# A change to a kernel

A Trainium2 kernel in Tile. Each change is traced through the code before it is run; then its result is given, and at the end why.

## The inputs

From the reference program:

~~~python
D_MODEL = 1024
BATCH = 1
SEQ = 256
DEPTH = 2
N_MEM = 256
HEAD_DIM = 64
MIX_WIDTH = 3 * D_MODEL // 4
MIX_HEADS = MIX_WIDTH // HEAD_DIM
MEM_WIDTH = D_MODEL - MIX_WIDTH
MEM_HEADS = 4
MEM_HEAD_DIM = MEM_WIDTH // MEM_HEADS
DECAY_LORA = 64
AAA_LORA = 64
GATE_LORA = 128
LORA_TOTAL = DECAY_LORA + AAA_LORA + GATE_LORA
RWKV_COLS = 3 * MIX_WIDTH + LORA_TOTAL
CHUNK = 128
GMLP_GROUPS = MIX_HEADS
D_FF = 11 * D_MODEL // 4
N_EXPERTS = 8
TOP_K = 2
N_A = (DEPTH + 1) // 2
N_B = DEPTH // 2
RMS_EPS = 1e-6
GN_EPS = 64e-5
LN_EPS = 1e-5
kernel_name = "hybrid_rwkv7_gmlp_memxattn_moe"
_drawn_inputs = setup_inputs
def setup_inputs(seed: int = 0) -> dict:
    key = jax.random.key(seed)
    ks = iter(jax.random.split(key, 40))
    nrm = lambda shape, scale: jax.random.normal(next(ks), shape, jnp.float32) * scale
    gain = lambda shape: 1.0 + nrm(shape, 0.02)
    d = D_MODEL
    return {
        "x": nrm((BATCH, SEQ, d), 1.0),
        "mem": nrm((BATCH, N_MEM, d), 1.0),
        "mem_norm_g": gain((d,)),
        "norm1_g": gain((DEPTH, d)),
        "w_kv_mem": nrm((DEPTH, d, 2 * MEM_WIDTH), d ** -0.5),
        "w_out": nrm((DEPTH, d, d), d ** -0.5),
        "norm2_g": gain((DEPTH, d)),
        "rwkv_w_in": nrm((N_A, d, RWKV_COLS + MEM_WIDTH), d ** -0.5),
        "rwkv_mu": jax.random.uniform(next(ks), (N_A, RWKV_COLS), jnp.float32, 0.0, 1.0),
        "rwkv_w0": jax.random.uniform(next(ks), (N_A, MIX_WIDTH), jnp.float32, -5.0, -0.5),
        "rwkv_w2": nrm((N_A, DECAY_LORA, MIX_WIDTH), 0.5 * DECAY_LORA ** -0.5),
        "rwkv_a0": nrm((N_A, MIX_WIDTH), 0.1),
        "rwkv_a2": nrm((N_A, AAA_LORA, MIX_WIDTH), AAA_LORA ** -0.5),
        "rwkv_g2": nrm((N_A, GATE_LORA, MIX_WIDTH), GATE_LORA ** -0.5),
        "rwkv_k_k": 0.85 + nrm((N_A, MIX_WIDTH), 0.05),
        "rwkv_k_a": 1.0 + nrm((N_A, MIX_WIDTH), 0.05),
        "rwkv_r_k": nrm((N_A, MIX_HEADS, HEAD_DIM), 0.1),
        "rwkv_lnx_w": gain((N_A, MIX_WIDTH)),
        "rwkv_lnx_b": nrm((N_A, MIX_WIDTH), 0.02),
        "ffn_w_gu": nrm((N_A, d, 2 * D_FF), d ** -0.5),
        "ffn_w_down": nrm((N_A, D_FF, d), D_FF ** -0.5),
        "gmlp_w_in": nrm((N_B, d, 2 * MIX_WIDTH + MEM_WIDTH), d ** -0.5),
        "gmlp_v_ln_g": gain((N_B, MIX_WIDTH)),
        "gmlp_v_ln_b": nrm((N_B, MIX_WIDTH), 0.02),
        "gmlp_w_s": nrm((N_B, GMLP_GROUPS, CHUNK, CHUNK), 0.5 * CHUNK ** -0.5),
        "gmlp_b_s": 1.0 + nrm((N_B, GMLP_GROUPS, CHUNK), 0.02),
        "moe_router": nrm((N_B, d, N_EXPERTS), d ** -0.5),
        "moe_w_gu": nrm((N_B, N_EXPERTS, d, 2 * D_FF), d ** -0.5),
        "moe_w_down": nrm((N_B, N_EXPERTS, D_FF, d), D_FF ** -0.5),
        "final_norm_g": gain((d,)),
    }
def setup_inputs(seed=0):
    import zlib
    import numpy as np
    out = dict(_drawn_inputs(seed))
    spreads = {}
    factors = {'mem_norm_g': 3.955,
     'gmlp_v_ln_g': 78.681,
     'gmlp_v_ln_b': 64.0,
     'final_norm_g': 25.167,
     'rwkv_lnx_w': 9.791,
     'rwkv_lnx_b': 9.857,
     'gmlp_b_s': 24.333,
     'norm2_g': 4.217}
    for name, (base, spread) in spreads.items():
        noise = np.random.default_rng([zlib.crc32(name.encode()), seed]).standard_normal(out[name].shape)
        drawn = base * np.exp(spread * noise) if base else spread * noise
        out[name] = __import__('jax').numpy.asarray(drawn.astype(out[name].dtype))
    for name, factor in factors.items():
        out[name] = (out[name] * factor).astype(out[name].dtype)
    return out
~~~

## The kernel

This version passes the check below. Parts that the changes do not touch are left out, as marked.

~~~python
import math
from contextlib import ExitStack
import concourse.bass as bass
import concourse.tile as tile
from concourse import mybir
from concourse._compat import with_exitstack
F32 = mybir.dt.float32
F32R = mybir.dt.float32r
I32 = mybir.dt.int32
U32 = mybir.dt.uint32
AF = mybir.ActivationFunctionType
ALU = mybir.AluOpType
AX = mybir.AxisListType
PSUM = bass.MemoryType.PSUM
D = 1024
T = 256
KD = D // 128
MIX = 768
NB = MIX // 128
DFF = 2816
KF = DFF // 128
NE = 8
CH = 64
NC = T // CH
NM = NB * NC
# ... lines 26 to 35 left out
        self.ap, self.at, at = ap, {}, 0
# ... lines 37 to 54 left out
def trunk(ctx: ExitStack, tc: tile.TileContext, a: dict, out: bass.AP, dbg=None, full=True):
# ... lines 56 to 59 left out
    ctx.enter_context(tc.manual_schedule(engines={mybir.EngineType.SP}))
    const = ctx.enter_context(tc.tile_pool(name="const", bufs=1))
    small = ctx.enter_context(tc.tile_pool(name="small", bufs=2))
    ps0 = ExitStack()
    md = ctx.enter_context(tc.tile_pool(name="md", bufs=1))
    sqp = ps0.enter_context(tc.tile_pool(name="sqp", bufs=5))
    psA = ps0.enter_context(tc.tile_pool(name="psA", bufs=2, space=PSUM))
    psB = ps0.enter_context(tc.tile_pool(name="psB", bufs=2, space=PSUM))
    psC = ps0.enter_context(tc.tile_pool(name="psC", bufs=3, space=PSUM))
# ... lines 69 to 72 left out
    mm_bank = lambda: bank(psB, "mm")
    acc_bank = lambda: bank(psC, "acc")
    sum_bank = lambda: bank(psD, "sum")
    def mm(o, l, r, start, stop, loose=False):
        pe.matmul(o, l, r, start=start, stop=stop, skip_group_check=loose)
    f256 = lambda name: sqp.tile([128, T], F32, name=name, tag="f256")
    f512 = lambda name: sqp.tile([128, 2, T], F32, name=name, tag="f512", bufs=3)
    flat = lambda t: t.rearrange("p a b -> p (a b)")
    pair = lambda p: p.rearrange("p (a t) -> p a t", a=2)
# ... lines 82 to 95 left out
    class Stream:
# ... lines 97 to 100 left out
        def fetch(self, src):
            n1, n2 = src.shape[1], src.shape[2]
# ... lines 103 to 113 left out
        def fetch_cols(self, w, c0, n):
            if self.early:
                return self.early.pop(0)
            return [self.fetch(v) for v in w.cols(c0, n)]
        def part(self, v):
            n1, n2 = v.shape[1], v.shape[2]
# ... lines 120 to 127 left out
        def blocks(self, w, c0, n):
            vs = self.fetch_cols(w, c0, n)
            kk = vs[0].shape[1]
            width = min(n, max(128, self.size // kk))
            step = self.size // width
            for c in range(0, n, width):
                parts = [self.part(v[:, k:k + step, c:c + width]) for v in vs for k in range(0, kk, step)]
                for j in range(0, width, 128):
                    yield [[part[i][:, k, j:j + 128] for part in parts for k in range(step)] for i in range(2)]
# ... lines 137 to 165 left out
    def lin_cm(o, w, x):
        for k in range(KD):
            mm(o, w[0][k], x[0][k], k == 0, False)
            mm(o, w[1][k], x[0][k], False, False)
            mm(o, w[0][k], x[1][k], False, k == KD - 1)
    def lin_tm(o, w, x, t0, more=False):
        for k in range(KD):
# ... lines 173 to 175 left out
            mm(o, xh, w[1][k], False, k == KD - 1, more)
    def banks_cm(ws_, w, c0, n, x, piece=512, between=False):
        p = None
        pieces = (ws_.blocks(w, c, min(piece, c0 + n - c)) for c in range(c0, c0 + n, piece))
        for j, u in enumerate(u for blocks_ in pieces for u in blocks_):
            if j % 2 == 0:
                p = lin_bank()
            lin_cm(p[:, (j % 2) * T:(j % 2) * T + T], u, x)
            if j % 2 == 1:
                yield p
            elif between:
                yield None
    def ahead(items):
        items = iter(items)
        now = next(items)
        for after in items:
            yield now
            now = after
        yield now
    blocks = lambda t: [t[:, k, :] for k in range(t.shape[1])]
    def split(hi, lo, src, scale=None):
        if scale is None:
            act.activation(hi, src, AF.Copy)
            dve.tensor_tensor(lo, src, hi.bitcast(F32), op=ALU.subtract)
        else:
            act.activation(hi, src, AF.Copy, scale=scale)
            dve.scalar_tensor_tensor(lo, src, scale, hi.bitcast(F32), op0=ALU.mult, op1=ALU.subtract)
    def rstd_of(pool_, ss, n, eps, name):
        r = pool_.tile(list(ss.shape), F32, name=name, tag=name)
        dve.tensor_scalar(r, ss, 1.0 / n, eps, op0=ALU.mult, op1=ALU.add)
# ... lines 206 to 208 left out
    def new_n(pl):
        return (blocks(pl.tile([128, KD, T], F32R, name="nh", tag="nh")),
                blocks(pl.tile([128, KD, T], F32R, name="nl", tag="nl")))
    w0stack = ExitStack()
    raw0 = raw_buffer(w0stack, "raw0", 2048)
    ws = Stream(w0stack, "0", 512, [raw0], 4, "left")
    rl = w0stack.enter_context(tc.tile_pool(name="rl", bufs=1))
    bstack = ExitStack()
    rb = bstack.enter_context(tc.tile_pool(name="rb", bufs=1))
    astack = ExitStack()
    ra = astack.enter_context(tc.tile_pool(name="ra", bufs=1))
    ws.raws.append(lambda: ra.tile([128, NM * 2 * CH], F32, name="rawa", tag="ba"))
    x_tm = md.tile([128, 2, D], F32, name="x_tm", tag="x2")
    x_n = rb.tile([128, 2, D], F32, name="x_n", tag="vT")
    m_tm = md.tile([128, 2, D], F32, name="m_tm", tag="kv")
    scr = rl.tile([128, 2, D], F32, name="scr", tag="BK0")
    for c in range(2):
        sp.dma_start(x_tm[:, c, :], a["x"][0, c * 128:c * 128 + 128, :])
    rows = [("mem_norm_g", a["mem_norm_g"], 8), ("norm1_g", a["norm1_g"], 16),
            ("rwkv_mu", a["rwkv_mu"], 20), ("rwkv_w0", a["rwkv_w0"], 6), ("rwkv_a0", a["rwkv_a0"], 6),
            ("rwkv_k_k", a["rwkv_k_k"], 6), ("rwkv_k_a", a["rwkv_k_a"], 6), ("rwkv_r_k", a["rwkv_r_k"], 6),
            ("rwkv_lnx_w", a["rwkv_lnx_w"], 6), ("rwkv_lnx_b", a["rwkv_lnx_b"], 6), ("norm2_g", a["norm2_g"], 16)]
    ngain, nrows = 24, sum(n for _, _, n in rows)
    early = rl.tile([128, 2048], F32, name="early", tag="rawb")
    w2a2, cmask = early[:, :MIX], early[:, MIX:MIX + T]
    grow, prow = early[:ngain, 1024:1152], early[:nrows - ngain, 1152:1280]
    col = {}
    at = 0
    for i, (name, ap, n) in enumerate(rows):
# ... lines 238 to 243 left out
    wr = const.tile([128, KD, NE], F32, name="wr")
    pool.dma_start(wr, a["moe_router"][0].rearrange("(k p) e -> p k e", p=128))
    g2 = rb.tile([128, MIX], F32, name="g2")
    pool.dma_start(g2, a["rwkv_g2"][0])
    KT, VM = [], []
    pcol = const.tile([128, nrows], F32, name="pcol")
    P = lambda name, b: pcol[:, col[name] + b:col[name] + b + 1]
    omu = const.tile([128, 20], F32, name="omu")
    oka = const.tile([128, 6], F32, name="oka")
    def rms(src, scr, both):
        ss = small.tile([128, 2], F32, name="ss", tag="ss")
        act.activation(scr[:, 0, :], src[:, 0, :], AF.Square, accum_out=ss[:, 0:1])
        if both:
# ... lines 257 to 261 left out
    def turned(src, k, mm_bank):
        p = pair(mm_bank())
# ... lines 264 to 267 left out
    def normed(src, r, scaled, gain, n, mm_bank):
        for c in range(2):
            dve.tensor_scalar(scaled[:, c, :], src[:, c, :], r[:, c:c + 1], None, op0=ALU.mult)
        for k in range(0, KD, 2):
            p = turned(scaled, k, mm_bank)
            for i in range(2):
                if len(n) == 1:
                    act.activation(n[0][k + i], p[:, i, :], AF.Copy, scale=P(gain[0], gain[1] + k + i))
                else:
                    split(n[0][k + i], n[1][k + i], p[:, i, :], P(gain[0], gain[1] + k + i))
    class Norm:
        def __init__(self, gain, n):
            self.gain, self.n = gain, n
        def add(self, k, src):
            split(self.n[0][k], self.n[1][k], src, P(self.gain[0], self.gain[1] + k))
        def squares(self, k, total):
            sq = f512("sqn") if k else total
            act.activation(sq, xT[:, k:k + 2, :], AF.Square)
            if k:
                dve.tensor_tensor(total, total, sq, op=ALU.add)
            if k == KD - 2:
                self.p = mm_bank()
# ... lines 290 to 292 left out
        def scale(self, pl, ss=None):
            r = rstd_of(small, self.p[:, 0:2] if ss is None else ss, D, 1e-6, "rs")
            p = mm_bank()
            for c in range(2):
                pe.transpose(p[:, c * 128:c * 128 + 128], r[:, c:c + 1].to_broadcast([128, 128]), ident)
            rows_ = pl.tile([128, T], F32, name="rows")
            act.activation(rows_, p[:, :T], AF.Copy)
            return r, rows_[:, None, :].to_broadcast([128, 2, T])
    def mem_kv(ws_, i, mh):
        for p in banks_cm(ws_, laid("w_kv_mem", i), 0, 256, mh, 256):
            act.activation(flat(KT[i]), p, AF.Copy)
        yield
        w = ws.cols(laid("w_kv_mem", i), 256, 256)
        p = pair(lin_bank())
        for m in range(2):
            lin_tm(p[:, m, :], w, mh, m * 128)
        act.activation(VM[i], p, AF.Copy)
    def mem_attn(i, qT, hi, lo, bank, sum_bank, tile, pr, together):
        st = small.tile([128, 4, 2, 3], F32, name="st", tag="st")
        prs, po = {}, [None]
        def scores(h):
            half = slice(64 * (h % 2), 64 * (h % 2) + 64)
            prs[h] = pr(h)
            p = pair(bank())
            for c in range(2):
                mm(p[:, c, :], qT[half, h // 2, c * 128:c * 128 + 128], KT[i][half, h // 2, :], True, True)
            dve.tensor_reduce(st[:, h, :, 0], p, axis=AX.X, op=ALU.max)
            dve.tensor_scalar(st[:, h, :, 0], st[:, h, :, 0], -0.125, None, op0=ALU.mult)
            for c in range(2):
                act.activation(prs[h][:, c, :], p[:, c, :], AF.Exp, bias=st[:, h, c, 0:1], scale=0.125,
# ... lines 323 to 328 left out
        def values(h):
# ... lines 330 to 332 left out
            p = pair(bank())
# ... lines 334 to 337 left out
            act.activation(pT, p, AF.Copy)
# ... lines 339 to 342 left out
        for f, h in ([(f, h) for f in (scores, values) for h in range(4)] if together else
                     [(f, h) for h in range(4) for f in (scores, values)]):
            f(h)
            yield
    def some(pieces, n):
        for _ in range(n):
            next(pieces, None)
    preload(AF.Sqrt)
    p = acc_bank()
    for _ in range(14):
        mm(p[:, :128], ones, ones, True, True)
    pg = mm_bank()
    pe.transpose(pg[:, :ngain], grow, ident[:ngain, :ngain])
    dve.tensor_copy(pcol[:, :ngain], pg[:, :ngain])
    n1f = ra.tile([128, KD, T], F32, name="n1f", tag="kr")
    normed(x_tm, rms(x_tm, scr, True), x_n, ("norm1_g", 0), [blocks(n1f)], mm_bank)
    bones = const.tile([128, 128], F32, name="bones")
    pool.memset(bones, 0.0)
    pool.memset(bones[0:64, 0:64], 1.0)
    pool.memset(bones[64:128, 64:128], 1.0)
    cent = rl.tile([128, 128], F32, name="cent")
    dve.scalar_tensor_tensor(cent, bones, -1.0 / 64, ident, op0=ALU.mult, op1=ALU.add)
    gmask = rl.tile([128, 128], F32, name="gmask")
    for s in range(2):
        h = slice(64 * s, 64 * s + 64)
        dve.tensor_scalar(gmask[h, 0:64], jp[h, 64 * s:64 * s + 64], 0.0, None, op0=ALU.is_gt)
        dve.tensor_scalar(gmask[h, 64:128], jp[h, 64 * s:64 * s + 64], 0.0, None, op0=ALU.is_ge)
    pool.memset(cmask, 1.0)
    pool.memset(cmask[:, 0:T:CH], 0.0)
    pg = mm_bank()
    pe.transpose(pg[:, :nrows - ngain], prow, ident[:nrows - ngain, :nrows - ngain])
    dve.tensor_copy(pcol[:, ngain:], pg[:, :nrows - ngain])
    dve.tensor_scalar(omu, pcol[:, col["rwkv_mu"]:col["rwkv_mu"] + 20], -1.0, 1.0, op0=ALU.mult, op1=ALU.add)
    dve.tensor_scalar(oka, pcol[:, col["rwkv_k_a"]:col["rwkv_k_a"] + 6], -1.0, 1.0, op0=ALU.mult, op1=ALU.add)
    dve.tensor_tensor(wr, wr, pcol[:, col["norm2_g"] + KD:col["norm2_g"] + 2 * KD, None].to_broadcast([128, KD, NE]),
                      op=ALU.mult)
    w_in = laid("rwkv_w_in", 0)
    def lerp(dst, ps, j):
        act.activation(dst, ps, AF.Copy, scale=omu[:, j:j + 1])
        dve.scalar_tensor_tensor(dst[:, 1:], ps[:, :T - 1], P("rwkv_mu", j), dst[:, 1:], op0=ALU.mult, op1=ALU.add)
    n1 = []
    def split_n1():
        n1.extend(md.tile([128, KD, T], F32R, name=n, tag=n) for n in ("nh", "nl"))
        for k in range(0, KD, 2):
# ... lines 387 to 411 stand in the diff
                if done:
                    done(p)
                yield p
            return products()
        return begin
    def mem_keys(i):
        def begin():
            us = list(ws.blocks(laid("w_kv_mem", i), 0, 256))
            def products():
                p = lin_bank()
                for j in range(2):
                    lin_cm(p[:, j * T:j * T + T], us[j], mh)
                    if j == 0:
                        yield None
                act.activation(flat(KT[i]), p, AF.Copy)
                yield p
            return products()
        return begin
    def mem_values(i):
        def begin():
            w = ws.cols(laid("w_kv_mem", i), 256, 256)
            def products():
                p = pair(lin_bank())
                for m in range(2):
                    lin_tm(p[:, m, :], w, mh, m * 128)
                    if m == 0:
                        yield None
                act.activation(VM[i], p, AF.Copy)
                yield p
# ... lines 441 to 443 left out
    def mem_rows():
        def begin():
            def turns():
                mh.extend(new_n(md))
                for c in range(2):
                    dve.tensor_scalar(m_tm[:, c, :], m_tm[:, c, :], rm[:, c:c + 1], None, op0=ALU.mult)
                for k in range(0, KD, 2):
                    p = turned(m_tm, k, lin_bank)
                    for i in range(2):
                        split(mh[0][k + i], mh[1][k + i], p[:, i, :], P("mem_norm_g", k + i))
                    if k == KD - 2:
                        kv = md.tile([128, 8, T], F32, name="kv", tag="kv")
                        for i in range(2):
                            KT.append(kv[:, 4 * i:4 * i + 2, :])
                            VM.append(kv[:, 4 * i + 2:4 * i + 4, :])
                    yield None
            return turns()
        return begin
    rawb = lambda: rl.tile([128, 2048], F32, name="rawb", tag="rawb")
    def values_of(i):
        def done(p):
            for j in range(2):
# ... lines 466 to 474 stand in the diff
    lora = rb.tile([128, 2, T], F32, name="lora")
    p = whole_bank()
    for c in range(2):
        sp.dma_start(m_tm[:, c, :], a["mem"][0, c * 128:c * 128 + 128, :])
    for j in range(2):
        lerp(lora[:, j, :], p[:, j * T:(j + 1) * T], 18 + j)
    act.activation(lora[0:64, 0, :], lora[0:64, 0, :], AF.Tanh)
    act.activation(lora[:, 1, :], lora[:, 1, :], AF.Sigmoid)
    pack = ra.tile([128, 4, NB, T], F32, name="pack", tag="pack")
    cum, PD, av, am = [pack[:, i] for i in range(4)]
    for b in range(0, NB, 2):
        p, pa = mm_bank(), acc_bank()
        for j in range(2):
            c = slice((b + j) * 128, (b + j) * 128 + 128)
            mm(p[:, j * T:j * T + T], w2a2[0:64, c], lora[0:64, 0, :], True, True)
            mm(pa[:, j * T:j * T + T], w2a2[64:128, c], lora[64:128, 0, :], True, True)
        for j in range(2):
            sg = f256("sg")
            act.activation(sg, p[:, j * T:j * T + T], AF.Sigmoid, bias=P("rwkv_w0", b + j))
            act.activation(av[:, b + j, :], pa[:, j * T:j * T + T], AF.Sigmoid, bias=P("rwkv_a0", b + j))
            dve.tensor_tensor_scan(cum[:, b + j, :], cmask, sg, 0.0, op0=ALU.mult, op1=ALU.add)
            dve.tensor_scalar(am[:, b + j, :], av[:, b + j, :], P("rwkv_k_a", b + j), oka[:, b + j:b + j + 1],
                              op0=ALU.mult, op1=ALU.add)
    act.activation(PD, cum, AF.Exp, scale=-EM)
    PC = rb.tile([128, NB, NC], F32, name="PC")
    pool.tensor_copy(PC, PD.rearrange("p b (c j) -> p b c j", c=NC)[:, :, :, CH - 1])
    act.activation(cum, cum, AF.Exp, scale=EM)
    dve.tensor_tensor(am, am, cum, op=ALU.mult)
    dve.tensor_tensor(av, av, cum, op=ALU.mult)
    AR = rb.tile([128, NB, NC, 2, CH], F32, name="AR")
    BKs = [rl.tile([128, n, NC, 3, CH], F32, name="BK", tag=f"BK{i}") for i, n in enumerate((4, 2))]
    BK = [t[:, b] for t in BKs for b in range(t.shape[1])]
    bv = rb.tile([128, NB, T], F32, name="bv")
    c4 = lambda t, b: t[:, b, :].rearrange("p (c j) -> p c j", c=NC)
    sel2 = bones[:, 0:128:64]
    def per_head(o, r, n):
        ex = f512("ex")
        act.activation(flat(ex)[:, :128 * n].rearrange("p (h d) -> p h d", d=64),
                       r[:, :, None].to_broadcast([128, 2 * n, 64]), AF.Copy)
        for j in range(n):
            pe.transpose(o[:, j, :], flat(ex)[:, 128 * j:128 * j + 128], ident)
    kstack = ExitStack()
    kp = kstack.enter_context(tc.tile_pool(name="kp", bufs=2))
    for i in range(3):
        p = whole_bank()
        pn = acc_bank()
        nk = small.tile([128, 2, 2, 2], F32, name="nk", tag="nk")
        kT = kp.tile([128, 2, T], F32, name="kT", tag="kT")
        for j in range(2):
            b = 2 * i + j
            lerp(kT[:, j, :], p[:, j * T:(j + 1) * T], 6 + b)
            sq = f256("sqk")
            act.activation(sq, kT[:, j, :], AF.Square, scale=P("rwkv_k_k", b))
            for c in range(2):
                mm(pn[:, 4 * j + 2 * c:4 * j + 2 * c + 2], sq[:, c * 128:c * 128 + 128], sel2, True, True)
        nk_ = nk.rearrange("p a b c -> p (a b c)")
        dve.tensor_scalar(nk_, pn[:, :8], 1e-24, None, op0=ALU.max)
        act.activation(nk_, nk_, AF.Sqrt)
        dve.reciprocal(nk_, nk_)
        p = mm_bank()
        per_head(p.rearrange("p (n t) -> p n t", n=4), nk_, 4)
        for j in range(2):
            b = 2 * i + j
            kk = f256("kk")
            dve.scalar_tensor_tensor(kk, kT[:, j, :], P("rwkv_k_k", b), p[:, j * T:j * T + T],
                                     op0=ALU.mult, op1=ALU.mult)
            kk = kk.rearrange("p (c j) -> p c j", c=NC)
            dve.scalar_tensor_tensor(AR[:, b, :, 0, 1:], kk[:, :, 1:], -1.0, c4(PD, b)[:, :, :CH - 1],
                                     op0=ALU.mult, op1=ALU.mult)
            act.activation(AR[:, b, :, 0, 0], kk[:, :, 0], AF.Copy, scale=-1.0)
            dve.tensor_tensor(BK[b][:, :, 0, :], kk, c4(av, b), op=ALU.mult)
# ... lines 546 to 553 stand in the diff
    rat = astack.enter_context(tc.tile_pool(name="rat", bufs=1))
    TT = rat.tile([128, NM, CH], F32, name="TT")
    W = rat.tile([128, NB, NC, CH], F32, name="W")
    sstack = ExitStack()
    rs_ = sstack.enter_context(tc.tile_pool(name="rs", bufs=1))
    banks2 = lambda: [acc_bank().rearrange("p (m c) -> p m c", c=32) for _ in range(2)]
    ND = rs_.tile([128, 32, 32], F32, name="ND", tag="ND")
    GM = flat(W.rearrange("p b c j -> p (b c) j"))[:, :NM * 32].rearrange("p (m i) -> p m i", i=32)
    top16 = rs_.tile([128, 1], F32, name="top16")
    pool.memset(ND[:, NM:], 0.0)
    pool.memset(GM[:, :, 0:16], 0.0)
    pool.memset(top16, 0.0)
    for r in range(0, 128, 32):
        pool.memset(top16[r:r + 16], 1.0)
    NL = rs_.tile([128, 32, 32], F32, name="NL", tag="NL")
    TL = TT.rearrange("p m i -> p (m i)")[:, :1024].rearrange("p (i j) -> p i j", i=32)
    prod = rs_.tile([128, 512], F32, name="prod", tag="prod")
    pool.memset(TL, 0.0)
    pool.memset(flat(TL)[:, 0:1024:33], 1.0)
    pn = banks2()
    for b in range(NB):
        for c in range(NC):
            m = b * NC + c
            for s, q, r in quads:
                h, k = halves[s], slice(32 * q, 32 * q + 32)
                mm(pn[m // 16][r, m % 16, :], BK[b][h, c, 0, k], AR[h, b, c, 0, k], True, True)
    for p, (m0, m1) in zip(pn, runs):
        act.activation(ND[:, m0:m1], p[:, :m1 - m0], AF.Copy)
        act.activation(GM[:, m0:m1, 16:32], p[:, :m1 - m0, 16:32], AF.Copy, scale=top16)
    dve.transpose(NL, ND.rearrange("p m i -> p i m"))
    def sub(t, off, dims):
        base = t[:, 0, 0:1]
        return bass.AP(tensor=base.tensor, offset=base.offset + off, ap=[list(base.ap[0])] + dims)
    for i in range(1, 16):
        pr = prod[:, :2 * i * i].rearrange("p (q c j) -> p q c j", q=2, c=i)
        dve.tensor_tensor(pr, sub(TL, 0, [[528, 2], [1, i], [32, i]]), sub(NL, 32 * i, [[528, 2], [0, i], [1, i]]),
                          op=ALU.mult)
        dve.tensor_reduce(sub(TL, 32 * i, [[528, 2], [1, i]]), pr, axis=AX.X, op=ALU.add)
    T32 = rs_.tile([128, 32, 32], F32, name="T32", tag="NL")
    T32t = rs_.tile([128, 32, 32], F32, name="T32t", tag="ND")
    dve.transpose(T32.rearrange("p m j -> p j m"), TL.rearrange("p i j -> p j i"))
    dve.transpose(T32t.rearrange("p m i -> p i m"), TL)
# ... lines 596 to 628 stand in the diff
        for c in range(NC):
            for s in range(2):
# ... lines 631 to 652 stand in the diff
        for s in range(2):
            h = halves[s]
            p = mm_bank().rearrange("p (m d) -> p m d", d=CH)
            for i in range(2):
                for c in range(NC):
                    pe.transpose(p[:, i * NC + c, :], flat(BK[b + i][h, c, s:s + 2, :]), ident[h, h])
            act.activation(BKt[:, s, b * NC:(b + 2) * NC, :], p, AF.Copy)
    for j in (32, 0):
        act.activation(TT[:, :, j:j + 32], T32t[:, :NM], AF.Copy)
    for s in range(2):
        pool.memset(TT[64 * s + 32:64 * s + 64, :, 0:32], 0.0)
    pz = banks2()
    for m in range(NM):
        for s in range(2):
            lo_, hi_ = slice(64 * s, 64 * s + 32), slice(64 * s + 32, 64 * s + 64)
            mm(pz[m // 16][hi_, m % 16, :], G[lo_, s, m, 32:64], T32[lo_, m, :], True, True)
    Z2 = rs_.tile([128, NM, 32], F32, name="Z2", tag="Z")
    for p, (m0, m1) in zip(pz, runs):
        act.activation(Z2[32:64, m0:m1], p[32:64, :m1 - m0], AF.Copy)
        dve.tensor_copy(Z2[96:128, m0:m1], p[96:128, :m1 - m0])
    for c in range(1, NC):
        p = mm_bank().rearrange("p (b v) -> p b v", v=CH)
        for b in range(NB):
            for h in halves:
                mm(p[h, b, :], AR[h, b, c, 0, :], ident[h, h], True, True)
        act.activation(AR[:, :, c, 0, :], p[:, :NB, :], AF.Copy)
    pz = banks2()
    for m in range(NM):
        for s in range(2):
            lo_, hi_ = slice(64 * s, 64 * s + 32), slice(64 * s + 32, 64 * s + 64)
            mm(pz[m // 16][lo_, m % 16, :], Z2[hi_, m, :], TT[hi_, m, 32:64], True, True)
    for p, (m0, m1) in zip(pz, runs):
        act.activation(TT[0:32, m0:m1, 32:64], p[0:32, :m1 - m0], AF.Copy)
        dve.tensor_copy(TT[64:96, m0:m1, 32:64], p[64:96, :m1 - m0])
    dbg("TT", TT.rearrange("p a b -> p (a b)"))
    some(flow, 1)
    VU = ra.tile([128, 2, NM, CH], F32, name="VU", tag="kr")
    slot = lambda s, c: (c + 1) % NC if s else c
    for b in range(NB):
        p = mm_bank().rearrange("p (w d) -> p w d", w=4)
        for w in range(4):
            f = (w + 3) % 4
# ... lines 695 to 700 stand in the diff
        for b in range(NB):
            for s in range(2):
# ... lines 703 to 708 stand in the diff
    dve.tensor_tensor(eye2, ident[:, 0:64], ident[:, 64:128], op=ALU.add)
# ... lines 710 to 717 stand in the diff
                mm(p[h, b, :], TT[h, b * NC + c, :], AR[h, b, c, 0, :], True, True)
            for b, s, h in heads:
                mm(pt[h, b, :], AR[h, b, c, 0, :], TT[h, b * NC + c, :], True, True)
            dve.tensor_copy(Q[:, c::NC, :], p[:, :NB, :])
            act.activation(QT[:, c::NC, :], pt[:, :NB, :], AF.Copy)
        p = state(acc_bank)
        for b, s, h in heads:
            mm(p[h, b, :], TT[h, b * NC + c, :], W[h, b, c, :], True, True)
        act.activation(VU[0:64, 0, slot(0, c)::NC, :], p[0:64, :NB, :], AF.Copy)
        dve.tensor_copy(VU[64:128, 1, slot(1, c)::NC, :], p[64:128, :NB, :])
        if 0 < c < NC - 1:
            p = state(mm_bank)
# ... lines 730 to 747 stand in the diff
    mx = [blocks(mg[:, i]) + blocks(mo[i]) for i in range(2)]
    def ys(c):
        p = mm_bank().rearrange("p (b v) -> p b v", v=CH)
        pairs = [(b, s) for b in range(NB) for s in range(2)]
        for b, s in pairs:
            mm(p[halves[s], b, :], VU[:, s, b * NC + slot(s, c), :], G[:, s, b * NC + c, 64:128], b == 0,
               c == 0 and b == NB - 1, True)
        for b, s in pairs if c else ():
            h = halves[s]
            mm(p[h, b, :], S[(c - 1) % 3][h, b, :], AR[h, b, c, 1, :], False, b == NB - 1, True)
        act.activation(yT[:, :, c * CH:(c + 1) * CH], p[:, :NB, :], AF.Copy)
        act.activation(W[:, :, c], p[:, :NB, :], AF.Square)
    def group_norm(c0):
        t = slice(c0 * CH, c0 * CH + 128)
        p = sum_bank()
        for b in range(NB):
            mm(p[:, 2 * b:2 * b + 2], W[:, b, c0:c0 + 2, :].rearrange("p c v -> p (c v)"), sel2, True, True)
        rg = rstd_of(small, p[:, :2 * NB], 64, 64e-5, "rg")
        yield
        for b in range(0, NB, 3):
            p = mm_bank().rearrange("p (b t) -> p b t", b=4)
# ... lines 769 to 771 left out
            dve.tensor_tensor(y, y, gl[:, b:b + 3, t], op=ALU.mult)
            dve.tensor_tensor(y, y, bv[:, b:b + 3, t], op=ALU.add)
            split(mg[:, 0, b:b + 3, t], mg[:, 1, b:b + 3, t], y)
    def state_of(c):
        p = state(acc_bank)
        for b, s, h in heads:
            mm(p[h, b, :], BKt[:, s, b * NC + c, :], VU[:, s, b * NC + slot(s, c), :], b == 0, c == 0 and b == NB - 1, True)
        for b, s, h in heads if c else ():
            mm(p[h, b, :], AR[h, b, c, 0, :], S[c - 1][h, b, :], False, b == NB - 1, True)
        dve.tensor_tensor(S[c], p[:, :NB, :], PC[:, :, c, None].to_broadcast([128, NB, CH]), op=ALU.mult)
    def add_state(c):
        p = state(acc_bank)
        for b, s, h in heads:
            mm(p[h, b, :], QT[h, b * NC + c, :], S[c - 1][h, b, :], True, True)
        for s in range(2):
            u = VU[halves[s], s, slot(s, c)::NC, :]
            dve.tensor_tensor(u, p[halves[s], :NB, :], u, op=ALU.add)
    pr = ra.tile([128, 6, 2, T], F32, name="pr", tag="ba")
    attn = mem_attn(0, qT, blocks(mo[0]), blocks(mo[1]), acc_bank, sum_bank, lambda h: pr[:, 4 + h % 2], lambda h: pr[:, h], True)
# ... lines 791 to 804 stand in the diff
    ssx = small.tile([128, 2, 4], F32, name="ssx")
    def mixed():
        for c0 in range(0, D, 256):
            w = ws.cols(laid("w_out", 0), c0, 256)
            p = pair(lin_bank())
            for c in range(2):
                lin_tm(p[:, c, :], w, mx, c * 128)
            x = x_tm[:, :, c0:c0 + 256]
            dve.tensor_tensor(x, p, x, op=ALU.add)
            for c in range(2):
                act.activation(f256("sqx"), x[:, c, :], AF.Square, accum_out=ssx[:, c, c0 // 256:c0 // 256 + 1])
            yield c0 // 128
    early = [ws.fetch_cols(laid("w_out", 0), c0, 256) for c0 in (0, 256)]
    astack.close()
    bstack.close()
    raws1 = [raw_buffer(ctx, f"raw1{i}", 2048, "right") for i in range(6)][::-1]
    ws.raws = raws1
    early += [ws.fetch_cols(laid("w_out", 0), c0, 256) for c0 in (512, 768)]
    ws.early = early
    ws1 = Stream(ctx, "1", 1024, raws1, 4, "right")
    xp = ctx.enter_context(tc.tile_pool(name="xp", bufs=1, side="right"))
    xT = xp.tile([128, KD, T], F32, name="xT", tag="xT")
    n2 = new_n(md)
    nrm = Norm(("norm2_g", 0), n2)
    for k in ahead(mixed()):
        p = turned(x_tm, k, mm_bank)
        act.activation(xT[:, k:k + 2, :], p, AF.Copy)
        for i in range(2):
            nrm.add(k + i, p[:, i, :])
    ss = small.tile([128, 2], F32, name="ss", tag="ss")
    dve.tensor_reduce(ss, ssx, axis=AX.X, op=ALU.add)
    dbg("x_mix0", xT.rearrange("p a b -> p (a b)"))
    w0stack.close()
    ws = ws1
    fstack = ExitStack()
    fp = fstack.enter_context(tc.tile_pool(name="ffn", bufs=1))
    _, rn = nrm.scale(fp, ss)
    hh = fp.tile([128, KF, T], F32R, name="hh")
    hl = fp.tile([128, KF, T], F32R, name="hl")
    for i in range(0, KF, 4):
        n = min(4, KF - i)
        sil = [f512("sil") for _ in range(n // 2)]
        for part in range(2):
            for j, p in enumerate(banks_cm(ws, laid("ffn_w_gu", 0), part * DFF + 128 * i, 128 * n, n2)):
                if part == 0:
                    dve.tensor_tensor(sil[j], pair(p), rn, op=ALU.mult)
                    act.activation(sil[j], sil[j], AF.Silu)
                else:
                    up = f512("up")
                    dve.tensor_tensor(up, pair(p), rn, op=ALU.mult)
# ... lines 855 to 857 left out
    pd = [pair(acc_bank()) for _ in range(3)] + [pair(sum_bank())]
    n1 = new_n(md)
    nrm = Norm(("norm1_g", 8), n1)
    for i, n in [(i, min(4, KF - i)) for i in range(0, KF, 4)]:
        end = i + n == KF
        wd = [(i + j, w) for j, w in enumerate(ws.rows(laid("ffn_w_down", 0), i, n))]
        for o, k, (lh, ll) in ([(o, k, w) for o in range(KD) for k, w in wd] if end else
                               [(o, k, w) for k, w in wd for o in range(KD)]):
# ... lines 866 to 870 left out
            if k == KF - 1 and o % 2:
                dve.tensor_tensor(xT[:, o - 1:o + 1, :], pd[o // 2], xT[:, o - 1:o + 1, :], op=ALU.add)
                for j in (o - 1, o):
                    nrm.add(j, xT[:, j, :])
    total = fp.tile([128, 2, T], F32, name="total")
    for o in range(0, KD, 2):
# ... lines 877 to 879 left out
    ws.raws += [raw_buffer(ctx, f"raw2{i}", 2048, "right") for i in range(4)]
    mr = ctx.enter_context(tc.tile_pool(name="mr", bufs=1, side="right"))
    before = mr.tile([128, 128], F32, name="before")
    dve.tensor_scalar(before, jp, 0.0, None, op0=ALU.is_gt)
# ... lines 884 to 887 left out
    gstack = ExitStack()
    gp = gstack.enter_context(tc.tile_pool(name="gm", bufs=1))
    lng = gp.tile([128, MIX], F32, name="lng")
    lnb = gp.tile([128, MIX], F32, name="lnb")
    wsr = gp.tile([128, 12, 128], F32, name="wsr", tag="mgh")
    vg = gp.tile([128, 2, MIX], F32, name="vg", tag="vg")
# ... lines 894 to 900 left out
    pool.dma_start(lng, bc(a["gmlp_v_ln_g"], MIX))
    pool.dma_start(lnb, bc(a["gmlp_v_ln_b"], MIX))
# ... lines 903 to 906 left out
    rc_, rn = nrm.scale(gp)
    w_in = laid("gmlp_w_in", 0)
    qT = gp.tile([128, 2, T], F32, name="qT1")
    for p in banks_cm(ws, w_in, 2 * MIX, 256, n1):
        dve.tensor_tensor(qT, pair(p), rn, op=ALU.mult)
    mo = [[], []]
    pr = md.tile([128, 4, 2, T], F32, name="pr", tag="x2")
    attn = mem_attn(1, qT, mo[0], mo[1], mm_bank, sum_bank, lambda h: f512("pT"), lambda h: pr[:, h], True)
    some(attn, 4)
    for f, n in ((0, 512), (512, 256)):
        w = ws.cols(w_in, MIX + f, n)
        for c in range(2):
            p = lin_bank()
            lin_tm(p[:, :n], w, n1, c * 128)
            act.activation(vg[:, c, f:f + n], p[:, :n], AF.Gelu, scale=rc_[:, c:c + 1])
    for g in range(0, 12, 4):
        p = mm_bank().rearrange("p (g t) -> p g t", g=4)
        for i in range(4):
            pe.transpose(p[:, i, :], wsr[:, g + i, :], ident)
        dve.tensor_tensor(wsT[:, g:g + 4, :], p, upto[:, None, :].to_broadcast([128, 4, 128]), op=ALU.mult)
# ... lines 927 to 933 left out
    for c in range(2):
        dve.tensor_scalar(vg[:, c, :], vg[:, c, :], mv[:, c, 0:1], rv[:, c:c + 1], op0=ALU.subtract, op1=ALU.mult)
        dve.tensor_tensor(vg[:, c, :], vg[:, c, :], lng, op=ALU.mult)
        dve.tensor_tensor(vg[:, c, :], vg[:, c, :], lnb, op=ALU.add)
    mg = [gp.tile([128, NB, T], F32R, name="mgh", tag="mgh"), mgl]
    for i, (n, g) in enumerate((("oh1", "lng"), ("ol1", "lnb"))):
        mo[i] += blocks(gp.tile([128, 2, T], F32R, name=n, tag=g))
    mx = [blocks(mg[i]) + mo[i] for i in range(2)]
    def spatial(b, u):
        p = acc_bank().rearrange("p (b c t) -> p b c t", b=2, c=2)
# ... lines 944 to 949 left out
        for i in range(2):
            dve.tensor_tensor(t[:, i, :].rearrange("p (c t) -> p c t", c=2), p[:, i, :, :],
                              bs[:, b + i, None, :].to_broadcast([128, 2, 128]), op=ALU.add)
# ... lines 953 to 955 left out
    for f, n in ((0, 512), (512, 256)):
        for p in banks_cm(ws, w_in, f, n, n1):
            u = f512("u")
            dve.tensor_tensor(u, pair(p), rn, op=ALU.mult)
            act.activation(u, u, AF.Gelu)
            some(attn, 2)
# ... lines 962 to 969 left out
    B3 = lambda t: t[:, :, None].to_broadcast([128, 2, NE])
# ... lines 971 to 976 left out
    def slots(e0, base):
        dm = mr.tile([128, 2, 2, 128], F32R, name="dm", tag="dm")
        at = pos[:, :, e0:e0 + 2]
        if base:
            at = me.tile([128, 2, 2], F32, name="at", tag="at", bufs=1)
            dve.tensor_scalar(at, pos[:, :, e0:e0 + 2], -float(base), None, op0=ALU.add)
# ... lines 983 to 987 left out
    def routes(then):
# ... lines 989 to 995 left out
        dve.tensor_tensor(sel, oh[0], oh[1], op=ALU.add)
        pl = acc_bank()
# ... lines 998 to 1008 left out
    def gates():
        ss = small.tile([128, 2], F32, name="ssm", tag="ss")
        dve.tensor_reduce(ss, ssq, axis=AX.X, op=ALU.add)
# ... lines 1012 to 1014 left out
        for c in range(2):
            act.activation(vv[:, c, 0:1], vv[:, c, 0:1], AF.Exp, scale=r[:, c:c + 1])
        dve.tensor_scalar(vv[:, :, 1], vv[:, :, 0], 1.0, None, op0=ALU.add)
# ... lines 1018 to 1046 left out
    held = None
# ... lines 1048 to 1082 left out
    psM = ctx.enter_context(tc.tile_pool(name="psM", bufs=2, space=PSUM))
    psG = ctx.enter_context(tc.tile_pool(name="psG", bufs=4, space=PSUM))
    gu_bank = lambda: bank(psG, "gu")
    mm_bank = lambda: bank(psM, "mm")
    y_bank = lambda: bank(psY, "py")
    me = ctx.enter_context(tc.tile_pool(name="me", bufs=2))
    mo = ctx.enter_context(tc.tile_pool(name="mo", bufs=1))
# ... lines 1090 to 1117 left out
    def gate_up(x, rs, hh, hl, step, at):
        for f in range(0, DFF, 512):
            n = min(512, DFF - f)
            ps = [gu_bank()[:, :n] for _ in range(2)]
# ... lines 1122 to 1133 left out
    def down(hh, hl, gw, step, at, last):
        py = [y_bank() for _ in range(2)]
# ... lines 1136 to 1149 left out
        yt = mo.tile([128, 2, 2, 512], F32R, name="ys", tag="ys")
        ys = [[yt[:, o, i] for i in range(2)] for o in range(2)]
# ... lines 1152 to 1195 left out
    def experts(base, feed):
        ahead_ = []
        def at(i, f, front=False):
# ... lines 1199 to 1211 left out
        for e in range(NE):
# ... lines 1213 to 1224 left out
            ys = down(hh, hl, gw[:, 0:1], step, at, last if e == NE - 1 else None)
# ... lines 1226 to 1265 left out
~~~

## The check

Each version is built for the chip and then run in the instruction-level simulator with its race detector on. The run must end, and the outputs must be finite and agree with the reference within bounds. A version can fail by a data race, a semaphore race, a deadlock, NaN or inf, wrong values, a read of memory that it has not written, or a refusal by the build. The simulator fills memory that was never written with NaN and refuses most reads of bytes that still belong to an earlier tile. Tile gives a tile its slot at its first write; tiles of one tag take their slots in the order in which the code first writes them, while other ready work may be reordered; a deadlock over slots is found when the kernel is built.

## Change 1, to the kernel above

~~~diff
--- before.py
+++ after.py
@@ -387,25 +387,18 @@
             act.activation(n1[0][:, k:k + 2], n1f[:, k:k + 2], AF.Copy)
             dve.tensor_tensor(n1[1][:, k:k + 2], n1f[:, k:k + 2], n1[0][:, k:k + 2].bitcast(F32), op=ALU.subtract)
         n1[:] = [blocks(t) for t in n1]
-    def project(c0, whole, done=None):
+    def project(c0, done=None):
         def begin():
             if c0 == MIX + 256:
                 ws.raws.append(rawb)
             elif c0 == 2 * MIX:
                 ws.raws = [raw0, rawb]
-            if not whole:
-                if not n1:
-                    split_n1()
-                us = list(ws.blocks(w_in, c0, 256))
-            else:
-                v = ws.fetch_cols(w_in, c0, 256)[0]
+            v = ws.fetch_cols(w_in, c0, 256)[0]
             def products():
                 p = lin_bank()
                 for j in range(2):
                     o = p[:, j * T:j * T + T]
-                    if not whole:
-                        lin_cm(o, us[j], n1)
-                    for k in range(KD if whole else 0):
+                    for k in range(KD):
                         mm(o, v[:, k, j * 128:j * 128 + 128], n1f[:, k, :], k == 0, k == KD - 1)
                     if j == 0:
                         yield None
@@ -466,9 +459,9 @@
                 lerp(vT[:, 2 * i + j, :T], p[:, j * T:(j + 1) * T], 12 + 2 * i + j)
             act.activation(vT[:, 2 * i:2 * i + 2, T:], vT[:, 2 * i:2 * i + 2, 0:CH], AF.Copy)
         return done
-    todo = [project(2304, True)] + [project(MIX + 256 * i, i < 2) for i in range(3)] + [project(256 * i, False) for i in range(3)]
-    todo += [project(2 * MIX + 256 * i, False, values_of(i)) for i in range(3)]
-    todo += [project(2560, False, lambda p: act.activation(flat(qT), p, AF.Copy)), mem_rows()]
+    todo = [project(2304)] + [project(MIX + 256 * i) for i in range(3)] + [project(256 * i) for i in range(3)]
+    todo += [project(2 * MIX + 256 * i, values_of(i)) for i in range(3)]
+    todo += [project(2560, lambda p: act.activation(flat(qT), p, AF.Copy)), mem_rows()]
     todo += [f(i) for i in range(2) for f in (mem_keys, mem_values)]
     flow = (p for units in ahead(begin() for begin in todo) for p in units)
     whole_bank = lambda: next(p for p in flow if p is not None)
@@ -546,8 +539,6 @@
             dve.tensor_tensor(BK[b][:, :, 1, :], c4(kT, j), c4(am, b), op=ALU.mult)
             act.activation(BK[b][:, :, 2, :], BK[b][:, :, 0, :], AF.Copy)
     kstack.close()
-    order = ExitStack()
-    order.enter_context(tc.manual_schedule(engines={mybir.EngineType.PE}))
     halves = [slice(0, 64), slice(64, 128)]
     quads = [(s, q, slice(64 * s + 32 * q, 64 * s + 32 * q + 32)) for s in range(2) for q in range(2)]
     runs = ((0, 16), (16, NM))
@@ -596,33 +587,24 @@
     rm = rms(m_tm, bv.rearrange("p b t -> p (b t)")[:, None, :D].to_broadcast([128, 2, D]), False)
     vT = rb.tile([128, NB, T + CH], F32, name="vT")
     qT = rb.tile([128, 2, T], F32, name="qT")
-    def bonus(i, ts):
-        def f():
-            pb = mm_bank()
-            for j in range(2):
-                mm(pb[:, j * T:j * T + T], bones, ts[j], True, True)
-            act.activation(bv[:, 2 * i:2 * i + 2, :], pair(pb), AF.Copy)
-        return f
-    later = []
     for i in range(3):
         p = whole_bank()
-        ts = []
+        pb = mm_bank()
         for j in range(2):
             b = 2 * i + j
             rT = f256("rT")
             lerp(rT, p[:, j * T:(j + 1) * T], b)
             dve.tensor_tensor(AR[:, b, :, 1, :], rT.rearrange("p (c j) -> p c j", c=NC), c4(PD, b), op=ALU.mult)
-            ts.append(f256("bt"))
-            dve.scalar_tensor_tensor(ts[j].rearrange("p (c j) -> p c j", c=NC), AR[:, b, :, 1, :], P("rwkv_r_k", b),
+            t = f256("bt")
+            dve.scalar_tensor_tensor(t.rearrange("p (c j) -> p c j", c=NC), AR[:, b, :, 1, :], P("rwkv_r_k", b),
                                      BK[b][:, :, 1, :], op0=ALU.mult, op1=ALU.mult)
-        for f in later:
-            f()
-        later = [bonus(i, ts)]
+            mm(pb[:, j * T:j * T + T], bones, t, True, True)
+        act.activation(bv[:, 2 * i:2 * i + 2, :], pair(pb), AF.Copy)
+    order = ExitStack()
+    order.enter_context(tc.manual_schedule(engines={mybir.EngineType.PE}))
     G = ra.tile([128, 2, NM, 128], F32, name="G", tag="pack")
     for b in range(NB):
-        if b == 1:
-            later[0]()
-        if b % 2 == 0:
+        if b % 2:
             some(flow, 1)
         bank_ = mm_bank if b % 2 else acc_bank
         ps = [bank_().rearrange("p (c i) -> p c i", c=NC) for _ in range(2)]
@@ -631,22 +613,22 @@
                 h = halves[s]
                 mm(ps[s][:, c, :], flat(BK[b][h, c, s:s + 2, :]), flat(AR[h, b, c, :, :]), True, True)
         for s in range(2):
-            dve.tensor_tensor(G[:, s, b * NC:(b + 1) * NC, :], ps[s],
-                              gmask[:, None, :].to_broadcast([128, NC, 128]), op=ALU.mult)
-    def within(left, right):
-        p = banks2()
+            act.activation(G[:, s, b * NC:(b + 1) * NC, :], ps[s], AF.Copy)
+    def within(left, right, bank_):
+        p = [bank_().rearrange("p (m c) -> p m c", c=32) for _ in range(2)]
         for m in range(NM):
             for s, q, r in quads:
                 mm(p[m // 16][r, m % 16, :], left[r, m, :], right[r, m, :], True, True)
         return [(p[i][:, :m1 - m0], slice(m0, m1)) for i, (m0, m1) in enumerate(runs)]
     Z = rs_.tile([128, NM, 32], F32, name="Z", tag="Z")
-    (p0, w0), (p1, w1) = within(GM, T32)
+    (p0, w0), (p1, w1) = within(GM, T32, mm_bank)
     act.activation(Z[:, w0], p0, AF.Copy)
     dve.tensor_copy(Z[:, w1], p1)
     some(flow, 1)
-    for t, lr in ((T32, (T32t, Z)), (T32t, (Z, T32t))):
-        for p, w in within(*lr):
-            dve.tensor_tensor(t[:, w], p, t[:, w], op=ALU.add)
+    both = within(T32t, Z, acc_bank) + within(Z, T32t, mm_bank)
+    for i, (p, w) in enumerate(both):
+        t = T32t if i > 1 else T32
+        dve.tensor_tensor(t[:, w], p, t[:, w], op=ALU.add)
     some(flow, 1)
     BKt = ra.tile([128, 2, NM, CH], F32, name="BKt", tag="ba")
     for b in range(0, NB, 2):
@@ -695,6 +677,10 @@
             mm(p[:, w, :], vT[:, b, f * CH:f * CH + 128], cent, True, True)
         act.activation(VU[0:64, 1, b * NC:(b + 1) * NC, :], p[0:64, :, 64:128], AF.Copy)
         act.activation(VU[64:128, 0, b * NC:(b + 1) * NC, :], p[64:128, :, 0:64], AF.Copy)
+    for b in range(NB):
+        for s in range(2):
+            g = G[:, s, b * NC:(b + 1) * NC, :]
+            dve.tensor_tensor(g, g, gmask[:, None, :].to_broadcast([128, NC, 128]), op=ALU.mult)
     sstack.close()
     for c in range(NC):
         p = mm_bank().rearrange("p (b v) -> p b v", v=CH)
@@ -703,6 +689,18 @@
                 h, o = halves[s], halves[1 - s]
                 mm(p[h, b, :], G[o, s, b * NC + c, 0:64], VU[o, s, b * NC + slot(s, c), :], True, True)
         act.activation(W[:, :, c], p[:, :NB, :], AF.Copy)
+    gl = rl.tile([128, NB, T], F32, name="gl", tag="BK1")
+    def gate():
+        for b in range(0, NB, 2):
+            dve.tensor_tensor(bv[:, b:b + 2, :], bv[:, b:b + 2, :], vT[:, b:b + 2, :T], op=ALU.mult)
+            p = mm_bank()
+            for j in range(2):
+                mm(p[:, j * T:j * T + T], g2[:, (b + j) * 128:(b + j) * 128 + 128], lora[:, 1, :], True, True)
+            for j in range(2):
+                act.activation(gl[:, b + j, :], p[:, j * T:j * T + T], AF.Copy, scale=P("rwkv_lnx_w", b + j))
+                dve.scalar_tensor_tensor(bv[:, b + j, :], bv[:, b + j, :], P("rwkv_lnx_b", b + j), p[:, j * T:j * T + T],
+                                         op0=ALU.add, op1=ALU.mult)
+            yield
     rat2 = astack.enter_context(tc.tile_pool(name="rat2", bufs=1))
     S = [rat2.tile([128, NB, CH], F32, name=f"S{i}") for i in range(3)]
     eye2 = rat2.tile([128, CH], F32, name="eye2")
@@ -710,8 +708,10 @@
     heads = [(b, s, halves[s]) for b in range(NB) for s in range(2)]
     Q, QT = [G[:, i, :, 0:64] for i in range(2)]
     state = lambda bank: bank().rearrange("p (b v) -> p b v", v=CH)
+    gates = gate()
     for c in range(NC):
-        some(flow, 1)
+        some(flow, (2, 2, 2, 1)[c])
+        some(gates, c // 2)
         if c:
             p, pt = state(mm_bank), state(mm_bank)
             for b, s, h in heads:
@@ -730,18 +730,6 @@
             for b, s, h in heads:
                 mm(p[h, b, :], Q[h, b * NC + c, :], BKt[h, s, b * NC + c, :], True, True)
             dve.tensor_tensor(AR[:, :, c, 0, :], p[:, :NB, :], eye2[:, None, :].to_broadcast([128, NB, CH]), op=ALU.add)
-    gl = rl.tile([128, NB, T], F32, name="gl", tag="BK1")
-    def gate():
-        for b in range(0, NB, 2):
-            dve.tensor_tensor(bv[:, b:b + 2, :], bv[:, b:b + 2, :], vT[:, b:b + 2, :T], op=ALU.mult)
-            p = mm_bank()
-            for j in range(2):
-                mm(p[:, j * T:j * T + T], g2[:, (b + j) * 128:(b + j) * 128 + 128], lora[:, 1, :], True, True)
-            for j in range(2):
-                act.activation(gl[:, b + j, :], p[:, j * T:j * T + T], AF.Copy, scale=P("rwkv_lnx_w", b + j))
-                dve.scalar_tensor_tensor(bv[:, b + j, :], bv[:, b + j, :], P("rwkv_lnx_b", b + j), p[:, j * T:j * T + T],
-                                         op0=ALU.add, op1=ALU.mult)
-            yield
     yT = rb.tile([128, NB, T], F32, name="yT", tag="vT")
     mg = rl.tile([128, 2, NB, T], F32R, name="mg", tag="BK0")
     mo = [rl.tile([128, 2, T], F32R, name=n) for n in ("oh", "ol")]
@@ -791,14 +779,11 @@
     fill = lambda: some(flow, 1)
     other = lambda: some(attn, 1)
     norms = [group_norm(c0) for c0 in (0, 2)]
-    norm = lambda i: lambda: some(norms[i], 1)
-    gates = gate()
-    steps_ = [lambda: state_of(0), fill, lambda: state_of(1), lambda: add_state(1), fill, lambda: state_of(2), lambda: add_state(2),
-              fill, lambda: ys(0), fill, lambda: add_state(3), lambda: ys(1), lambda: some(gates, 3), norm(0), fill, lambda: ys(2), fill, norm(0),
-              lambda: ys(3), other, other, norm(1), other, other, fill, norm(1)]
-    steps_ += [fill, fill, fill, other, other, other, other]
-    for f in steps_:
-        f()
+    for f in (lambda: state_of(0), fill, lambda: state_of(1), lambda: add_state(1), gates, lambda: state_of(2), lambda: add_state(2),
+              fill, lambda: add_state(3), lambda: ys(0), lambda: ys(1), other, lambda: ys(2), other, norms[0], fill, lambda: ys(3),
+              other, other, norms[0], norms[1], fill, other, fill, norms[1], other, other, fill, other, fill):
+        f() if callable(f) else some(f, 1)
+    some(attn, 99)
     some(flow, 99)
     order.close()
     ws.raws.append(lambda: md.tile([128, 2048], F32, name="rawc", tag="nl"))
~~~

### Trace

1. The hunks in order.
   - `project` drops `whole`. Every projection reads raw fp32 `v` and `n1f` (pool `ra`, tag `kr`), and `split_n1` is never called.
   - `todo` follows the new signature.
   - PE `manual_schedule` starts later, after the receptance loop.
   - The bonus product `pb` moves inline.
   - `some(flow, 1)` in the G loop moves to odd `b`.
   - `G` is written unmasked by ScalarE. The mask is applied in place after the VU loop.
   - `within` takes a bank function, and both updates are computed before either is added.
   - `gl`/`gate` move up, and `gates` is advanced inside the chunk loop.
   - `some(flow, (2, 2, 2, 1)[c])` replaces one unit per chunk.
   - The tail list is reordered.

2. The operands of the new product: `mm(o, v[:, k, j * 128:j * 128 + 128], n1f[:, k, :], k == 0, k == KD - 1)`. `v` is 128 x 8 x 256 fp32, 8 KiB per partition, 2048 elements of a raw buffer. `n1f[:, k, :]` is 128 x 256 fp32 in SBUF. The output is 256 fp32 columns, half of a 2 KiB bank. Each half is one start-to-stop group, and the second starts after the first has closed. Its start clears bits, not data, as the Trainium skill's PSUM page states, so the first half survives. The form is the same one that the `whole` units used, and it is legal.

3. Who else holds the bytes of `n1f`? `n1f = ra.tile([128, KD, T], F32, name="n1f", tag="kr")`, and `ra` has `bufs=1`. The other tile of that tag is `VU = ra.tile([128, 2, NM, CH], F32, name="VU", tag="kr")`. So every reader of `n1f` must be able to finish before the first write of `VU`. In the earlier version, the readers were three whole projections and `split_n1`, all early. Now project(2560) reads it too. The question is where its matmuls fall relative to `VU`.

4. Counting the flow. Each project yields twice: `None` after j = 0, then `p`. The order is U0 = 2304, U1 to U3 keys, U4 to U6 receptance, U7 to U9 values, U10 = 2560, then `mem_rows` with four yields, and the four memory units.
   - `whole_bank()` for lora: U0 finished.
   - Three key trips: U1 to U3 finished.
   - Three receptance trips: U4 to U6 finished, 14 yields used.
   - G loop at b = 1, 3, 5: U7a, U7b, U8a.
   - After Z: U8b. After the T32 updates: U9a.
   - After `dbg("TT", ...)`: `some(flow, 1)` gives U9b.

   The code from the G loop to this point is printed without a gap, so no other call intervenes. The count agrees with need: `VU` reads `vT[:, b, ...]` up to b = 5, and U9's `done` writes those rows just before.

5. `VU` is then written by `act.activation(VU[0:64, 1, b * NC:(b + 1) * NC, :], ...)` for b = 0 to 5. Next the in-place mask, then the W loop, whose PE instructions are `mm(p[h, b, :], G[o, s, b * NC + c, 0:64], VU[o, s, ...], True, True)`. Only in the chunk loop at c = 0 does `some(flow, 2)` run U10a and U10b: sixteen matmuls, eight per half, that read `n1f`.

6. Could `ahead` have issued them earlier? It runs `begin()` of U10 before the first unit of U9 is given out, but `begin` only fetches `v`. The matmuls sit in `products()`, a generator body that runs at the `next` calls of c = 0. They stand after `VU` in program order.

7. The resulting waits. The first write of `VU` needs the one `kr` slot, so it waits for the release of `n1f`. That release depends on all accessors of `n1f`, the sixteen U10 matmuls among them. PE is under `manual_schedule` from before `G` until `order.close()`, so these matmuls stay behind the W loop's matmuls. The W matmuls read `VU` and wait for its ScalarE writes. The ring is: VU write -> release of `n1f` -> U10 matmuls -> PE order -> W matmuls -> VU write. Nothing in it can start, and no timing opens it.

8. Does the manual order really cover both ends? `order.enter_context(tc.manual_schedule(engines={mybir.EngineType.PE}))` now stands before `G = ra.tile(...)`, and the close comes after the tail list. Both the W loop and U10 lie inside. The later opening of the order does not move either one out.

9. Remaining places: `n1` is now an empty list, and no printed reader before `n1 = new_n(md)` uses it. `mh.extend(new_n(md))` takes `nh`/`nl` with no earlier holder in the printed lines. No fault here.

10. Unmasked `G`. `pz` reads `G[lo_, s, m, 32:64]`, rows 0 to 31 of a head against columns 32 to 63. With `jp` as column minus row, which its use in `before` and `gmask` suggests (its definition is left out), the strict mask is 1 across that block. The W loop comes after the mask, as do `ys` and the `Q` views. The values are the same.

11. `within` holds four banks: two `acc` of three and two `mm` of two. For `T32` it reads T32t and Z; for `T32t` it reads Z and T32t, both before the adds. In the old order, the T32 update changed neither T32t nor Z, so the results match. The `some(flow, 1)` calls use `lin_bank`, defined in left-out lines, and stand outside this span.

12. `gates`: `some(gates, c // 2)` gives 0, 0, 1, 1 steps, and the third comes as `gates` in the tail tuple, before `ys(0)` first writes `yT`, tag `vT`. `gl` takes tag `BK1`, whose last reader is the BKt transpose at b = 4, earlier on PE. `bv` products end before `norms[0]` reads them. This order holds.

13. Flow in the chunk loop: c = 0 finishes U10, c = 1 and c = 2 the four row units, c = 3 the first half of the keys. The first `fill` finishes KT[0], long before `other` reads it. Were U10 able to run, this part would be in order.

14. Weighing: the `kr` ring of step 7 is certain on every schedule that keeps the PE order, and it is met while slots are being given out, before any value is computed. The other places checked show no earlier fault. The kernel is expected to stop at the build with a deadlock between the slot of `VU` and the late reads of `n1f`.

Verdict before the run: it deadlocks (chance of passing: 4 in 100).

### Result

The version deadlocked.

~~~text
DeadlockException: Deadlock detected!
Tile VU_1412 (needed by I-1418, InstActivation from kernel.py::678) is waiting for a slot of tag 'kr' of pool 'ra' (bufs=1); all of that tag's slots are held by n1f_152.
Tile mm_1427 (needed by I-1428, InstMatmult from kernel.py::77) is waiting for a slot of tag 'mm' (without tag= or offset=, a tile's tag is its name) of pool 'psB' (bufs=2); all of that tag's slots are held by mm_1413, mm_1420.
Tile rawb_1747 (needed by I-1748, InstDMACopy from kernel.py::107) is waiting for a slot of tag 'rawb' (without tag= or offset=, a tile's tag is its name) of pool 'rl' (bufs=1); all of that tag's slots are held by rawb_1172.
If the tiles on a line above must be live at the same time, raise bufs= for their tag or give some of them another tag.
  line 1247, in kernel: with tile.TileContext(nc) as tc:
~~~

## Trying a fix

Step 7 found it: VU_1412, wanted by I-1418 at kernel.py::678, waits for tag 'kr' (bufs=1), held by n1f_152. The mm and rawb lines likely follow from it. U10's reads must precede VU; advancing the flow there keeps raw projections and needs no space.

~~~diff
--- before.py
+++ after.py
@@ -668,5 +668,5 @@
         dve.tensor_copy(TT[64:96, m0:m1, 32:64], p[64:96, :m1 - m0])
     dbg("TT", TT.rearrange("p a b -> p (a b)"))
-    some(flow, 1)
+    some(flow, 3)
     VU = ra.tile([128, 2, NM, CH], F32, name="VU", tag="kr")
     slot = lambda s, c: (c + 1) % NC if s else c
@@ -711,5 +711,5 @@
     gates = gate()
     for c in range(NC):
-        some(flow, (2, 2, 2, 1)[c])
+        some(flow, (0, 2, 2, 1)[c])
         some(gates, c // 2)
         if c:
~~~

The three advances give U9b, U10a and U10b, so every read of `n1f` precedes `VU` in code and in the PE order. Zero units at c = 0 leave the count for the later chunks as it was. The U10 fetch is already issued before U9a. The remaining risk is a fault hidden behind the deadlock, in left-out bank or raw-buffer lines, or in the reordered tail; the printed counts there agree. Chance of passing: 85 in 100.

The patched version passed the check.

The run confirms that with U9b, U10a and U10b before `VU` the build ends and the simulated values pass; the patched version was not run on a chip. The patch cures the fault. It moves the two units of 2560, which the change had placed at c = 0, in front of `VU`. Another tag for `n1f` would be another place, if pool `ra` has room, which the printed lines do not show.

## Why change 1 failed

The rule is in the code: with one slot for a tag, each reader of the earlier tile must be able to finish before the next tile's first write, and under `manual_schedule` PE keeps program order. The starting kernel was protected because 2560 read `n1`, which `split_n1` had copied out of `n1f` early.

The ring of the message closes before the W loop, inside the VU loop. The ScalarE writes of `VU` empty the `mm` banks, and `psB` has two. With those writes blocked, the banks of b = 0 and b = 1 stay held, and the bank of b = 2 is never given. PE stops at that `cent` matmul and never reaches 2560.

On a chip. The build stops while the instructions are being ordered, so no program exists and nothing reaches a chip.

The trace in hindsight. The verdict before the run was right. Steps 3, 4 and 6 decided it: the shared `kr` slot, the count of yields, and the place of the matmuls in `products()`. The ring that step 7 draws through the W loop's matmuls is real, but PE already stops at the third bank of the VU loop; the trace did not count those banks. The line on `rawb` was not foreseen either. Step 10 rests on the left-out definition of `jp`, and step 11 leaves `lin_bank` open for the same reason. The patched version keeps the unmasked `G`, the four banks of `within` and the moved `gates`, so its pass settles those doubts for the simulator.

To carry over. When a change makes a later unit of a generator read a tile whose single slot another tile will take, count the yields up to the other tile's first write. If the reading engine is held in program order, a read that stands behind an instruction of that engine that waits for the new tile is a deadlock, and the PSUM banks emptied by the blocked writes may close the ring sooner.
